# Two transformer blocks with FFNs, Fourier/latent mixing and sparse attention

A Trainium2 kernel in raw Bass, and a series of changes to it. Each change is traced through the code, then its result is given.

SP streams weight tiles into two `raw` slots, and Pool's `split` turns each tile into a high part `w_hi` and a remainder `w_lo`, so that PE forms each product from three matmuls. ACT runs the activations, squares and roots, while DVE does norms, modulation, gating and residual adds on `xT`. The weight ring is ordered by `raw_in`, `hi_done`, `split_done` and `tile_used`. Each FFN half loops over gate/up or up tiles into `ps` banks 0 to 3, builds `g_hi` and `g_lo`, and then runs the down products into the same four banks. All cross-engine order is explicit, through counting semaphores such as `f["silu"]`, `f["hid"]`, `f3["relu"]` and `f3["sq"]`.

## The inputs

The reference program's inputs, by name, type and shape:

~~~text
x: float32 [1, 512, 1024]
c: float32 [1, 1024]
positions: int32 [1, 512]
ada_w: float32 [1, 1024, 9216]
ada_b: float32 [1, 9216]
ffn1_norm: float32 [1, 1024]
ffn1_w_gate: float32 [1, 1024, 2816]
ffn1_w_up: float32 [1, 1024, 2816]
ffn1_w_down: float32 [1, 2816, 1024]
mix_norm: float32 [1, 1024]
w_in: float32 [1, 1024, 3232]
q_norm: float32 [1, 384]
w_q_up: float32 [1, 384, 768]
kv_norm: float32 [1, 256]
w_kv_up: float32 [1, 256, 1024]
w_fourier_out: float32 [1, 512, 1024]
w_mla_out: float32 [1, 512, 1024]
w_out: float32 [1, 1024, 1024]
ffn2_norm: float32 [1, 1024]
ffn2_w_gate: float32 [1, 1024, 2816]
ffn2_w_up: float32 [1, 1024, 2816]
ffn2_w_down: float32 [1, 2816, 1024]
final_norm: float32 [1024]
c_2: float32 [1, 1024]
positions_2: int32 [1, 512]
w_ada_2: float32 [1, 1024, 6144]
b_ada_2: float32 [1, 6144]
g_pre_mix_2: float32 [1, 1024]
g_post_mix_2: float32 [1, 1024]
g_pre_ffn_2: float32 [1, 1024]
g_post_ffn_2: float32 [1, 1024]
w_in_2: float32 [1, 1024, 2268]
cmp_pe_k_2: float32 [1, 32, 64]
cmp_pe_v_2: float32 [1, 32, 64]
cmp_w1_k_2: float32 [1, 2048, 128]
cmp_w2_k_2: float32 [1, 128, 64]
cmp_w1_v_2: float32 [1, 2048, 128]
cmp_w2_v_2: float32 [1, 128, 64]
w_out_2: float32 [1, 1024, 1024]
w_up_2: float32 [1, 1024, 4096]
w_down_2: float32 [1, 4096, 1024]
~~~

## The kernel

This version passes the check below. Parts that the changes do not touch are left out, as marked.

~~~python
from contextlib import ExitStack
import numpy as np
import concourse.bass as bass
from concourse import mybir
F32 = mybir.dt.float32
F32R = mybir.dt.float32r
I32 = mybir.dt.int32
ALU = mybir.AluOpType
ACT = mybir.ActivationFunctionType
AX = mybir.AxisListType.X
P = 128
D = 1024
T = 512
NC = D // P
NQ = T // P
D_FF = 2816
D_FF_2 = 4096
FOURIER, Q_RANK, KV_RANK, ROPE_1 = 512, 384, 256, 32
MLA_HEADS, NOPE, V_DIM = 8, 64, 64
QK = NOPE + ROPE_1
NSA_HEADS, NSA_KV, HD = 8, 2, 64
IDX_HEADS = 4
CMP_LEN, CMP_STRIDE = 32, 16
N_CMP = (T - CMP_LEN) // CMP_STRIDE + 1
TOPK = min(256, T // 4)
NEG = -1e30
TAKEN = -3e38
EPS = 1e-6
SLOT = 2048
N_VEC = 18
IN_Q = FOURIER
IN_KV = IN_Q + Q_RANK
IN_KR = IN_KV + KV_RANK
IN_GATE = IN_KR + ROPE_1
I2 = dict(qn=0, kc=512, vc=640, ks=768, vs=896, kw=1024, vw=1152, gl=1280, qd=1304, kd=1816, vd=1880,
          qi=1944, ki=2200, wi=2264)
ITERS = (6, 5)
FFN_TILES = 2 * sum(ITERS) + 16
W_FFN1 = 0
W_MIX = W_FFN1 + FFN_TILES
W_DFT_D = W_MIX + 5
W_DFT_S = W_DFT_D + 1
W_FO = W_DFT_S + 2
W_QUP = W_FO + 2
W_KVUP = W_QUP + 2
W_GATE = W_KVUP + 1
W_MLA = W_GATE + 8
W_OUT = W_MLA + 2
W_FFN2 = W_OUT + 4
W_IN2 = W_FFN2 + FFN_TILES
W_CMP = W_IN2 + 11
W_OUT2 = W_CMP + 4
W_FFN3 = W_OUT2 + 4
N_TILES = W_FFN3 + 32
ADA_1 = 9 * D // 256
ADA_STEPS = ADA_1 + 6 * D // 256
ADA_START = 8
K_ID, K_R64, K_R96, K_CAUSAL, K_CADD, K_CMUL, K_FREQ = 0, 128, 256, 352, 864, 992, 1120
K_COLS = 1122
V_FFN1, V_MIX, V_FFN2, V_FINAL, V_QN, V_KVN, V_ADA1 = 0, 8, 16, 24, 32, 35, 37
V_ADA2, V_PREMIX, V_POSTMIX, V_PREFFN, V_POSTFFN = 128, 176, 184, 192, 200
V_PE = 256
A_FFN1, A_MIX, A_FFN2, A_PREMIX, A_POSTMIX, A_PREFFN, A_POSTFFN, A_G1, A_G3 = range(0, 72, 8)
X_INIT, X_F1A, X_F1B, X_MIX, X_F2A, X_F2B, X_FINAL, X_ATT, X_END = range(0, 72, 8)
def constants():
# ... lines 66 to 82 left out
    k[NOPE:QK, K_FREQ] = np.tile(f1.astype(np.float32), 2)
    f2 = (10000.0 ** (-np.arange(32) / 32)).astype(np.float32)
    k[:, K_FREQ + 1] = np.tile(f2, 4)
# ... lines 86 to 91 left out
def build(nc, a, out, debug=None):
# ... lines 93 to 95 left out
    def place(name, shape, dt=F32, at=None):
        n = 4 * int(np.prod(shape[1:]))
        if at is None:
            at = used[0]
            used[0] += -(-n // 32) * 32
        return nc.alloc_sbuf_tensor_at(name, shape, dt, offset=at)
    def sem(name):
        return ctx.enter_context(nc.semaphore(name))
    raw = place("raw", [P, 2, SLOT])
    w_hi = place("w_hi", [P, 2, SLOT], F32R)
    w_lo = place("w_lo", [P, 2, SLOT], F32R)
    xT = place("xT", [P, NC, T])
    h_hi = place("h_hi", [P, NC, T], F32R)
    h_lo = place("h_lo", [P, NC, T], F32R)
    kst = place("kst", [P, K_COLS])
    ones = place("ones", [P, P])
    vec = place("vec", [P, 320])
    mod = place("mod", [P, 120])
    fac = place("fac", [P, 72])
    cT = place("cT", [P, 2, NC])
    eps = place("eps", [P, 2])
    rb = place("rb", [P, T])
    sq_sum = place("sq_sum", [P, T])
    std = place("std", [P, T])
    tt = place("tt", [P, 2, T])
    sq = place("sq", [P, 2, T])
    arena = used[0]
    end = nc.sbuf_usable_end
    KB = 1024
    def at(kb):
        assert arena + kb * KB <= end, kb
        return int(arena + kb * KB)
    x_nat = place("x_nat", [P, NQ, D], at=at(0))
    vnat = place("vnat", [P, 3, P], at=at(16))
    pe_nat = place("pe_nat", [32, 2, P], at=at(18))
    g_hi = place("g_hi", [P, 16, T], F32R, at=at(0))
    g_lo = place("g_lo", [P, 16, T], F32R, at=at(32))
# ... lines 133 to 183 left out
    ki = place("ki", [P, T], at=at(84.5))
    relu = place("relu", [P, 2, T], at=at(86.5))
    small2 = place("small2", [P, 64], at=at(90.5))
    y2 = place("y2", [P, NC, T], at=at(64))
# ... lines 188 to 192 left out
    ps = ctx.enter_context(nc.psum_tensor("ps", [P, 8, 512], F32))
    B_ADA, B_NORM, B_NORM2 = 4, 5, 6
    raw_in = [sem("raw_in0"), sem("raw_in1")]
    hi_done = sem("hi_done")
    split_done = sem("split_done")
    tile_used = sem("tile_used")
    x_in, kst_in, vec_in, pos_in, w2_in = sem("x_in"), sem("kst_in"), sem("vec_in"), sem("pos_in"), sem("w2_in")
    set_up = sem("set_up")
    x_tr, vec_tr, vec_ready, c_ready = sem("x_tr"), sem("vec_tr"), sem("vec_ready"), sem("c_ready")
    ada_in = [sem("ada_in0"), sem("ada_in1")]
    ada_summed, ada_mm, mod_read, fac_ready = sem("ada_summed"), sem("ada_mm"), sem("mod_read"), sem("fac_ready")
    dve_step, act_step, pool_step = sem("dve_step"), sem("act_step"), sem("pool_step")
    x_ready, y_ready = sem("x_ready"), sem("y_ready")
    n_sq, n_acc, n_sum, n_std, n_rb = (sem(f"norm_{s}") for s in ("sq", "acc", "sum", "std", "rb"))
    l_sq, l_acc, l_sum, l_std, l_rb = (sem(f"lat_{s}") for s in ("sq", "acc", "sum", "std", "rb"))
    h_t, h_hi_done, h_lo_done = sem("h_t"), sem("h_hi_done"), sem("h_lo_done")
    l_t, l_hi_done, l_lo_done = sem("l_t"), sem("l_hi_done"), sem("l_lo_done")
    ffn = [{s: sem(f"ffn{i}_{s}") for s in ("gu", "silu", "hid", "down")} for i in (1, 2)]
    f3 = {s: sem(f"ffn3_{s}") for s in ("up", "relu", "sq", "hid", "down")}
    win_mm, win_hi, win_free = sem("win_mm"), sem("win_hi"), sem("win_free")
# ... lines 213 to 229 left out
    def w2d(w):
        return w.rearrange("o (k p) m -> p (o k) m", p=P)
    def tile_plan():
        t = {}
        w_in, w_in2 = w2d(a["w_in"]), w2d(a["w_in_2"])
        def whole(src):
            return [(src, 0, src.shape[2], 0)], src.shape[1], src.shape[2]
        for j, (c0, n) in enumerate(((IN_Q, 256), (IN_Q + 256, 256), (IN_KV + P, P + ROPE_1), (0, 256), (256, 256))):
# ... lines 238 to 250 left out
        def parts(*names):
            loads, c = [], 0
            for name, n in names:
                first = I2[name] if isinstance(name, str) else I2[name[0]] + name[1]
                loads.append((w_in2[:, :, first:first + n], c, n, 0))
                c += n
            return loads, NC, c
# ... lines 258 to 280 left out
    def slot(t, n, kc, cols):
        return t[:, n % 2, 0:kc * cols].rearrange("p (k c) -> p k c", c=cols)
    def ffn_tiles(i):
        w = (W_FFN1, W_FFN2)[i]
        gate_w, up_w, down_w = (w2d(a[f"ffn{i + 1}_w_{s}"]) for s in ("gate", "up", "down"))
        halves, it0 = [], 0
        for iters in ITERS:
            halves.append((w, it0, iters))
            w += 2 * iters + 8
            it0 += iters
        return halves, gate_w, up_w, down_w
    def signal(ins, s, i, per, tiles=1):
        ins.then_inc(tile_used, tiles) if i % per == per - 1 else ins.then_inc(s, 1)
    def wait_product(eng, s, i, per, n0, tiles=1, before=0):
        if i % per == per - 1:
            eng.wait_ge(tile_used, n0 + (i // per + 1) * tiles)
        else:
            eng.wait_ge(s, before + i // per * (per - 1) + i % per + 1)
    ROT2 = [(W_IN2 + j, c) for j in (0, 1, 4, 5) for c in (0, 1)] + [(W_IN2 + 6, 0)]
    ROT2 += [(W_IN2 + j, c) for j in (7, 8, 9, 10) for c in (0, 1)]
    def wait_rot2(eng, i):
        if ROT2[i][1]:
            eng.wait_ge(tile_used, ROT2[i][0] + 1)
        else:
            eng.wait_ge(rp_mm, 6 + sum(1 - last for _, last in ROT2[:i + 1]))
    @block.sync
    def _(sp):
        sp.dma_start(kst[:], a["kst"]).then_inc(kst_in, 16)
        x_rows = a["x"].rearrange("o (c p) d -> p (o c) d", p=P)
        sp.dma_start(x_nat[:], x_rows).then_inc(x_in, 16)
        def ada_rows(s):
            w, c = (a["ada_w"], 256 * s) if s < ADA_1 else (a["w_ada_2"], 256 * (s - ADA_1))
            return w.rearrange("o (p j) n -> p (o j) n", j=NC), c
        def load_ada(s):
            w, c = ada_rows(s)
            if s >= 2:
                sp.wait_ge(ada_summed, s - 1)
            sp.dma_start(ada[:, s % 2], w[:, :, c:c + 256]).then_inc(ada_in[s % 2], 16)
        def load_tile(n):
            loads, kc, cols = plan[n]
            sp.wait_ge(split_done, n - 1)
            for src, c0, m, p0 in loads:
                sp.dma_start(slot(raw, n, kc, cols)[p0:p0 + src.shape[0], :, c0:c0 + m], src).then_inc(raw_in[n % 2], 16)
        def load_gu(n0, i, w, it0, u, first=False):
            if not first:
                sp.wait_ge(split_done, n0 + 2 * i + u - 1)
            src = w[:, :, bass.ds((i + it0) * 256, 256)]
            sp.dma_start(slot(raw, n0 + u, NC, 256), src).then_inc(raw_in[(n0 + u) % 2], 16)
        def load_down(n0, w, k0, kc, j, u):
            n = n0 + 2 * j + u
            sp.wait_ge(split_done, n - 1)
            sp.dma_start(slot(raw, n, kc, 256), w[:, k0 + u * kc:k0 + u * kc + kc, 256 * j:256 * j + 256]).then_inc(raw_in[n % 2], 16)
        for i in range(2):
            halves, gate_w, up_w, down_w = ffn_tiles(i)
            for half, (n0, it0, iters) in enumerate(halves):
                i0 = 0
                s0 = (ADA_START, ADA_START + 16, 38, 50)[2 * i + half]
                if n0 == 0:
# ... lines 339 to 344 left out
                    i0 = 1
                with sp.Fori(i0, iters) as it:
                    for u, w in enumerate((gate_w, up_w)):
                        load_gu(n0, it, w, it0, u)
                    for u in range(2):
                        s = s0 + u
                        w, c = ada_rows(s)
                        sp.wait_ge(ada_summed, it * 2 + (s - 1))
                        sp.dma_start(ada[:, s % 2], w[:, :, bass.ds(it * 512 + c, 256)]).then_inc(ada_in[s % 2], 16)
                kc = iters
                for j in range(4):
                    for u in range(2):
                        load_down(n0 + 2 * iters, down_w, 2 * it0, kc, j, u)
                    if i == 0 and j % 2 == 0:
                        for u in range(2):
                            load_ada(s0 + 2 * iters + j + u)
            if i == 0:
                for n in range(W_MIX, W_FFN2):
                    load_tile(n)
            else:
                for n in range(W_IN2, W_FFN3):
                    load_tile(n)
                    if n == W_CMP:
                        for j, name in enumerate(("cmp_w2_k_2", "cmp_w2_k_2", "cmp_w2_v_2")):
                            sp.wait_ge(split_done, n)
                            sp.dma_start(w2sb[:, j, :], a[name].rearrange("o p d -> p (o d)")).then_inc(w2_in, 16)
        up_w, down_w = w2d(a["w_up_2"]), w2d(a["w_down_2"])
        for half in range(2):
            n0 = W_FFN3 + 16 * half
            with sp.Fori(0, 4) as it:
                for u in range(2):
                    sp.wait_ge(split_done, it * 2 + (n0 + u - 1))
                    src = up_w[:, :, bass.ds(it * 512 + (2048 * half + 256 * u), 256)]
                    sp.dma_start(slot(raw, n0 + u, NC, 256), src).then_inc(raw_in[(n0 + u) % 2], 16)
            for j in range(4):
                for u in range(2):
                    load_down(n0 + 8, down_w, 16 * half, NC, j, u)
        for m in range(NC):
            sp.wait_ge(out_ev, m + 1)
            sp.dma_start(out.rearrange("o (c p) d -> p (o c) d", p=P)[:, :, P * m:P * m + P],
                         o_nat[:, :, P * m:P * m + P]).then_inc(out_done, 16)
        sp.wait_ge(out_done, 16 * NC)
    @block.gpsimd
    def _(pool):
        def split(n, kc, cols, i=0, per=0, first=False, rows=P):
            size = kc * cols
            src, hi, lo = (t[0:rows, n % 2, 0:size] for t in (raw, w_hi, w_lo))
            pool.wait_ge(raw_in[n % 2], i * (8 * per) + arrived[n])
            if not first:
                pool.wait_ge(tile_used, i * per + (n - 1))
            pool.tensor_tensor(hi[:, 0:8], src[:, 0:8], ones[:, 0:8], ALU.mult)
            hi_rest, src_rest = hi[:, 8:size], src[:, 8:size]
            pool.tensor_scalar(hi_rest, src_rest, 1.0, 1.0, ALU.mult, ALU.mult).then_inc(hi_done, 1)
            pool.wait_ge(hi_done, i * per + (n + 1))
            pool.tensor_tensor(lo, src, hi.bitcast(F32), ALU.subtract).then_inc(split_done, 1)
        def split_down(n0, kc):
            with pool.Fori(0, 4) as j:
                for u in range(2):
                    split(n0 + u, kc, 256, j, 2)
        for i in range(2):
            for n0, it0, iters in ffn_tiles(i)[0]:
                if n0 == 0:
                    pool.wait_ge(set_up, 1)
                    split(0, NC, 256, first=True)
                    split(1, NC, 256, first=True)
                with pool.Fori(1 if n0 == 0 else 0, iters) as it:
                    for u in range(2):
                        split(n0 + u, NC, 256, it, 2)
                split_down(n0 + 2 * iters, iters)
            for n in range(W_MIX, W_FFN2) if i == 0 else range(W_IN2, W_FFN3):
                split(n, *plan[n][1:])
        for half in range(2):
            n0 = W_FFN3 + 16 * half
            with pool.Fori(0, 4) as it:
                for u in range(2):
                    split(n0 + u, NC, 256, it, 2)
            split_down(n0 + 8, NC)
    def mla_units():
        return [dict(q=(lambda h, qc: q_all[:, h, P * qc:P * qc + P]), k=(lambda h, n: k_all[:, h, 0:n]), h=h,
                     width=lambda qc: T, mask=None, gate=None, scale=QK ** -0.5,
                     v=(lambda h, c: v_all[:, c, V_DIM * h:V_DIM * h + V_DIM]), causal=False,
                     first=True, last=True) for h in range(MLA_HEADS)]
    def half_of(t, h, c=None):
        r = HD * (h % 2)
        return t[r:r + HD] if c is None else t[r:r + HD, c]
    def causal_mask(qc):
        return kst[:, K_CAUSAL + T - P * (qc + 1):K_CAUSAL + T]
    SCORE_AT = [None, 0, 256, 640]
    def dsa_mask(qc):
        return causal_mask(0) if qc == 0 else score[:, SCORE_AT[qc]:SCORE_AT[qc] + P * (qc + 1)]
    def block2_units():
        units = []
        for h in range(NSA_HEADS):
            g = h // (NSA_HEADS // NSA_KV)
            for b, k in enumerate((ks, kw)):
                units.append(dict(
                    q=(lambda h, qc: half_of(qn, h, h // 2)[:, P * qc:P * qc + P]),
# ... lines 442 to 453 left out
    ATT = [dict(units=mla_units(), t0=0, u0=0, c0=0, pt=pt1, p=p1, small=small1),
           dict(units=block2_units(), t0=4 * MLA_HEADS, u0=MLA_HEADS, c0=4, pt=pt2, p=p2, small=small2)]
    B_S, B_T, B_O = (0, 1, 2), (3, 5), (6, 7)
    def pairs_done(units, u):
        return sum(x["last"] and x["h"] % 2 == 1 for x in units[:u + 1])
    @block.tensor
    def _(pe):
        def mm3(o, wh, wl, xh, xl, start, stop):
            pe.matmul(o, wh, xh, start=start, stop=False)
            pe.matmul(o, wh, xl, start=False, stop=False)
            return pe.matmul(o, wl, xh, start=False, stop=stop)
        def group(o, n, kc, cols, c0, m, xh, xl, k0=0, start=True, stop=True):
            wh, wl = slot(w_hi, n, kc, cols), slot(w_lo, n, kc, cols)
            for k in range(kc):
                last = mm3(o, wh[:, k, c0:c0 + m], wl[:, k, c0:c0 + m], xh[:, k0 + k], xl[:, k0 + k],
                           start and k == 0, stop and k == kc - 1)
            return last
        def norm_sum(i):
            pe.wait_ge(n_acc, 8 * i + 8)
            if i:
                pe.wait_ge(n_std, i)
            pe.matmul(ps[:, B_NORM], ones[:], sq_sum[:], start=True, stop=True).then_inc(n_sum, 1)
        def ada_mm_step(s, i=0, per=0, col=None):
            pe.wait_ge(ada_summed, i * per + (s + 1))
            for half in range(2):
                c = 2 * s + half
                o = ps[:, B_ADA, c:c + 1] if per == 0 else ps[:, B_ADA, bass.ds(i * (2 * per) + c, 1)]
                last = pe.matmul(o, ada_sum[:, s % 2, P * half:P * half + P], ones[:, 0:1], start=True, stop=True)
            last.then_inc(ada_mm, 1)
        pe.wait_ge(kst_in, 16)
        pe.wait_ge(x_in, 16)
        for m in range(NC):
# ... lines 486 to 495 left out
        last.then_inc(vec_tr, 1)
        pe.wait_ge(set_up, 1)
        norm_sum(0)
        for s in range(ADA_START):
            ada_mm_step(s)
        def run_ffn(i):
            f = ffn[i]
            halves = ffn_tiles(i)[0]
            pe.wait_ge(h_lo_done, (8, 24)[i])
            for half, (n0, it0, iters) in enumerate(halves):
                s0 = (ADA_START, ADA_START + 16, 38, 50)[2 * i + half]
                x0 = ((X_F1A, X_F1B), (X_F2A, X_F2B))[i][half]
                if half:
                    pe.wait_ge(x_ready, x0)
                pe.wait_ge(mod_read, (1, 2, 3, 3)[2 * i + half])
                with pe.Fori(0, iters) as it:
                    for u in range(2):
                        pe.wait_ge(split_done, it * 2 + (n0 + u + 1))
                        pe.wait_ge((f["silu"], f["hid"])[u], it * 2 + 2 * it0)
                        for m in range(2):
                            last = group(ps[:, 2 * u + m], n0 + u, NC, 256, P * m, P, h_hi, h_lo)
                            if m == 0:
                                last.then_inc(f["gu"], 1)
                        last.then_inc(tile_used, 1)
                    for u in range(2):
                        ada_mm_step(s0 + u, it, 2)
                pe.wait_ge(f["hid"], 2 * (it0 + iters))
                if i == 0:
                    pe.wait_ge(mod_read, 2)
                n1 = n0 + 2 * iters
                with pe.Fori(0, 2) as jj:
                    for jo in range(2):
                        pe.wait_ge(x_ready, jj * 4 + (x0 + 2 * jo - 2))
                        for u in range(2):
                            n = n1 + 2 * jo + u
                            pe.wait_ge(split_done, jj * 4 + (n + 1))
                            for m in range(2):
                                last = group(ps[:, 2 * jo + m], n, iters, 256, P * m, P, g_hi, g_lo,
                                             k0=iters * u, start=u == 0, stop=u == 1)
                            last.then_inc(tile_used, 1)
                    if i == 0:
                        for u in range(2):
                            ada_mm_step(s0 + 2 * iters + u, jj, 2)
        run_ffn(0)
        norm_sum(1)
        pe.wait_ge(h_lo_done, 16)
        def win_group(g, n, kc, cols, c0, m, xh, xl):
            if g >= 4:
                pe.wait_ge(win_free, g - 3)
            return group(ps[0:m, g % 4], n, kc, cols, c0, m, xh, xl)
        g = 0
        for j, outs in enumerate((((0, P), (P, P)), ((0, P), (P, P)), ((0, P), (64, QK)), ((0, P), (P, P)), ((0, P), (P, P)))):
            n = W_MIX + j
            pe.wait_ge(split_done, n + 1)
            for c0, m in outs:
                last = win_group(g, n, NC, plan[n][2], c0, m, h_hi, h_lo)
                signal(last, win_mm, g, 2)
                g += 1
        for i, (b, s) in enumerate(((B_NORM, sq_sum), (B_NORM2, sq_sum2))):
            pe.wait_ge(l_acc, (3, 5)[i])
            pe.matmul(ps[:, b], ones[:], s[:], start=True, stop=True).then_inc(l_sum, 1)
        n = W_DFT_D
        pe.wait_ge(split_done, n + 1)
# ... lines 559 to 588 left out
        pe.wait_ge(l_lo_done, 5)
        def rot(r, lhs, rows, src):
            pe.wait_ge(rp_raw, r + 1)
            if r >= 2:
                pe.wait_ge(rp_out, r - 1)
            pe.matmul(ps[0:rows, 2 + r % 2], lhs, src[0:rows, r % 2], start=True, stop=True).then_inc(rp_rot, 1)
        R96 = kst[0:QK, K_R96:K_R96 + QK]
        for r in range(10):
# ... lines 597 to 702 left out
        def flush():
            if pend[0] is not None:
                rot(9 + pend[0], R64, P, rp_raw2)
                pend[0] = None
        def proj(n, half):
            i = 9 + r[0]
            pe.wait_ge(rp_raw, i - 1)
            signal(group(ps[:, i % 2], n, NC, 256, P * half, P, h_hi, h_lo), rp_mm, half, 2)
            flush()
            pend[0] = r[0]
            r[0] += 1
        def next_tile(n):
            pe.wait_ge(split_done, n + 1)
# ... lines 716 to 805 left out
            if i % 2 == 0:
                next_tile(n)
            if i >= 4:
                pe.wait_ge(y_ready, i - 3)
            signal(group(ps[:, i % 4], n, NC, 256, P * (i % 2), P, h_hi, h_lo), wo2_mm, i, 2)
        norm_sum(5)
        norm_sum(6)
        pe.wait_ge(h_lo_done, 40)
        for half in range(2):
            n0 = W_FFN3 + 16 * half
            if half:
                pe.wait_ge(y_ready, 16)
            with pe.Fori(0, 4) as it:
                for u in range(2):
                    pe.wait_ge(split_done, it * 2 + (n0 + u + 1))
                    pe.wait_ge(f3["relu"], it * 4 + (16 * half - 2 + 2 * u if half or u else 0))
                    for m in range(2):
                        last = group(ps[:, 2 * u + m], n0 + u, NC, 256, P * m, P, h_hi, h_lo)
                        if m == 0:
                            last.then_inc(f3["up"], 1)
                    last.then_inc(tile_used, 1)
            pe.wait_ge(f3["hid"], 16 * half + 16)
            n1 = n0 + 8
            with pe.Fori(0, 2) as jj:
                for jo in range(2):
                    pe.wait_ge(y_ready, jj * 4 + (8 * half + 8 + 2 * jo - 2))
                    for u in range(2):
                        n = n1 + 2 * jo + u
                        pe.wait_ge(split_done, jj * 4 + (n + 1))
                        for m in range(2):
                            last = group(ps[:, 2 * jo + m], n, NC, 256, P * m, P, g_hi, g_lo,
                                         k0=8 * u, start=u == 0, stop=u == 1)
                        last.then_inc(tile_used, 1)
        norm_sum(7)
        for m in range(NC):
            pe.wait_ge(x_ready, X_END + m + 1)
            if m >= 4:
# ... lines 843 to 845 left out
            last.then_inc(out_tr, 1)
    def norm_squares(act, i, ready, first, src):
        for m in range(NC):
            act.wait_ge(ready, first + m + 1)
            if 8 * i + m >= 2:
                act.wait_ge(n_acc, 8 * i + m - 1)
            act.activation(sq[:, m % 2], src[:, m], ACT.Square).then_inc(n_sq, 1)
    def norm_root(act, i):
        act.wait_ge(n_sum, i + 1)
        if i:
            act.wait_ge(n_rb, i)
        act.activation(std[:], ps[:, B_NORM], ACT.Sqrt, scale=1.0 / D, bias=eps[:, 0:1]).then_inc(n_std, 1)
    def mod_high(act, i, shift):
        for m in range(NC):
            act.wait_ge(h_t, 8 * i + m + 1)
            act.activation(h_hi[:, m], tt[:, m % 2], ACT.Identity, bias=mod[:, shift + m:shift + m + 1]).then_inc(h_hi_done, 1)
    @block.scalar
    def _(act):
        def step(ins):
            steps[0] += 1
            ins.then_inc(act_step, 1)
            act.wait_ge(act_step, steps[0])
        steps = [0]
        def rows(v, lo, n, r, c=0):
            src = v.rearrange("o (m p) -> (o m) p", p=P) if len(v.shape) == 2 else v.rearrange("(m p) -> m p", p=P)
            act.dma_start(vnat[r:r + n, c, :], src[lo:lo + n]).then_inc(vec_in, 16)
        for j, name in enumerate(("c", "c_2")):
            act.dma_start(cT[:, j, :], a[name].rearrange("o (p j) -> p (o j)", j=NC)).then_inc(vec_in, 16)
        for name, n, r in (("ffn1_norm", 8, V_FFN1), ("mix_norm", 8, V_MIX), ("ffn2_norm", 8, V_FFN2),
                           ("final_norm", 8, V_FINAL), ("q_norm", 3, V_QN), ("kv_norm", 2, V_KVN), ("ada_b", 72, V_ADA1)):
            rows(a[name], 0, n, r)
        for name, n, r in (("b_ada_2", 48, V_ADA2), ("g_pre_mix_2", 8, V_PREMIX), ("g_post_mix_2", 8, V_POSTMIX),
                           ("g_pre_ffn_2", 8, V_PREFFN), ("g_post_ffn_2", 8, V_POSTFFN)):
            rows(a[name], 0, n, r - P, 1)
        for j, name in enumerate(("cmp_pe_k_2", "cmp_pe_v_2")):
            for u in range(2):
                act.dma_start(pe_nat[:, j, HD * u:HD * u + HD], a[name].rearrange("o l d -> (o l) d")).then_inc(vec_in, 16)
        act.wait_ge(vec_in, 16 * N_VEC)
        act.activation(cT[:, 0, :], cT[:, 0, :], ACT.Silu).then_inc(c_ready, 1)
        act.wait_ge(set_up, 1)
        norm_squares(act, 0, x_ready, X_INIT, xT)
        norm_root(act, 0)
        mod_high(act, 0, 0)
        def run_ffn(i):
            f = ffn[i]
            for half, (n0, it0, iters) in enumerate(ffn_tiles(i)[0]):
                with act.Fori(0, iters) as it:
                    for m in range(2):
                        act.wait_ge(f["gu"], it * 2 + (2 * it0 + 1)) if m == 0 else act.wait_ge(tile_used, it * 2 + (n0 + 1))
                        act.wait_ge(f["hid"], it * 2 + 2 * it0)
                        act.activation(sg[:, m], ps[:, m], ACT.Silu).then_inc(f["silu"], 1)
            norm_squares(act, (1, 3)[i], x_ready, (X_F1B, X_F2B)[i], xT)
        run_ffn(0)
        norm_root(act, 1)
        mod_high(act, 1, 24)
        for j in range(5):
            act.wait_ge(win_free, j + 1)
            act.wait_ge(l_acc, j - 1) if j >= 2 else act.wait_ge(n_acc, 16)
            act.activation(sq[:, j % 2], lat[:, j], ACT.Square).then_inc(l_sq, 1)
        for j in range(4):
            wait_product(act, win_mm, 6 + j, 2, W_MIX)
            act.copy(u_hi[:, j], ps[:, (6 + j) % 4]).then_inc(win_hi, 1)
        for i, (b, dst, n) in enumerate(((B_NORM, std, Q_RANK), (B_NORM2, rb, KV_RANK))):
            act.wait_ge(l_sum, i + 1)
            act.wait_ge(h_lo_done, 16)
# ... lines 911 to 919 left out
        for j in range(4):
            g = 18 + j
            wait_product(act, win_mm, j, 4, W_DFT_S, tiles=2, before=12)
            act.copy(u_hi[:, j], ps[:, g % 4]).then_inc(win_hi, 1)
        def sines(tab, src):
            b = src
            act.wait_ge(ang, 2 * b + 1)
            act.activation(tab[:, 0], tt[:, 0], ACT.Sin, scale=0.5).then_inc(sin_done, 1)
            act.wait_ge(ang, 2 * b + 2)
            act.activation(tab[:, 1], tt[:, 1], ACT.Sin, scale=-0.5, bias=eps[:, 1:2]).then_inc(sin_done, 1)
# ... lines 930 to 947 left out
        def attention(att, oh, first_chunk):
# ... lines 949 to 951 left out
            def exps(t):
# ... lines 953 to 955 left out
                if t >= 3:
                    act.wait_ge(at_tr, t0 + t - 2)
                src = ps[:, B_S[t % 3], 0:w] if x["mask"] is None else p[:, t % 3, 0:w]
                act.activation(p[:, t % 3, 0:w], src, ACT.Exp, bias=small[:, 8 + t % 8:9 + t % 8], scale=x["scale"],
                               accum_out=small[:, 16 + t % 8:17 + t % 8]).then_inc(at_exp, 1)
            def turn(t):
# ... lines 962 to 969 left out
            def out_high(u):
                x = units[u]
                if x["last"] and x["h"] % 2:
                    act.wait_ge(at_pv, u0 + u + 1)
                    pair = pairs_done(units, u) - 1
                    act.copy(oh[:, pair], ps[:, B_O[pair % 2]]).then_inc(o_hi_done, 1)
# ... lines 976 to 1000 left out
        def raw_copy(i):
            wait_rot2(act, i)
            act.wait_ge(rp_out, 9 + i - 1)
            act.copy(rp_raw2[:, (9 + i) % 2], ps[:, (9 + i) % 2]).then_inc(rp_raw, 1)
# ... lines 1005 to 1009 left out
        for j in range(12):
# ... lines 1011 to 1013 left out
            w = P * (2 + j // 4)
            act.activation(relu[:, j % 2, 0:w], ps[:, 6 + j % 2, 0:w], ACT.Relu).then_inc(ix_relu, 1)
        for i in range(4, 9):
            raw_copy(i)
# ... lines 1018 to 1039 left out
            act.wait_ge(cm_tr, qc + 1)
            act.copy(ptc[:, :, P * qc:P * qc + P],
                     ps[:, 3 * (qc % 2), 0:2 * P].rearrange("p (g q) -> p g q", g=2)).then_inc(cm_ev, 1)
        attention(ATT[1], h_hi, 0)
        norm_squares(act, 5, y_ready, 0, y2)
        norm_root(act, 5)
        norm_squares(act, 6, x_ready, X_ATT, xT)
        norm_root(act, 6)
        mod_high(act, 4, 72 + 24)
        for half in range(2):
            n0 = W_FFN3 + 16 * half
            with act.Fori(0, 4) as it:
                for j in range(4):
                    u, m = j // 2, j % 2
                    act.wait_ge(f3["up"], it * 2 + (8 * half + u + 1)) if m == 0 else act.wait_ge(tile_used, it * 2 + (n0 + u + 1))
                    act.wait_ge(f3["sq"], it * 4 + 16 * half)
                    act.activation(sg3[:, j], ps[:, j], ACT.Relu).then_inc(f3["relu"], 1)
        norm_squares(act, 7, y_ready, 16, y2)
        norm_root(act, 7)
    @block.vector
    def _(dve):
        count = [0]
        def step(ins):
            count[0] = count[0] + 1
            ins.then_inc(dve_step, 1)
            dve.wait_ge(dve_step, count[0])
        def column(t, c):
            return t[:, c:c + 1]
        step(dve.memset(eps[:, 0:1], EPS))
        step(dve.memset(eps[:, 1:2], float(np.pi / 2)))
        dve.memset(ones[:], 1.0).then_inc(set_up, 1)
        def norm_add(i, m):
            dve.wait_ge(n_sq, 8 * i + m + 1)
            if m == 0:
                if i:
                    dve.wait_ge(n_sum, i)
                    dve.wait_ge(n_acc, 8 * i)
                dve.tensor_copy(sq_sum[:], sq[:, 0]).then_inc(n_acc, 1)
            else:
                dve.wait_ge(n_acc, 8 * i + m)
                dve.tensor_tensor(sq_sum[:], sq_sum[:], sq[:, m % 2], ALU.add).then_inc(n_acc, 1)
        def norm_inverse(i):
            dve.wait_ge(n_std, i + 1)
            dve.reciprocal(rb[:], std[:]).then_inc(n_rb, 1)
            dve.wait_ge(n_rb, i + 1)
        def chunks_then_add(i, chunk):
            for m in range(NC + 1):
                if m < NC:
                    chunk(m)
                if m >= 1:
                    norm_add(i, m - 1)
# ... lines 1091 to 1103 left out
        def ada_step(s, i=0, per=0):
            b = s % 2
            c = 0 if s < ADA_1 else 1
            dve.wait_ge(ada_in[b], i * (8 * per) + 16 * (s // 2 + 1))
            if s >= 2:
                dve.wait_ge(ada_mm, i * per + (s - 1))
            step(dve.tensor_scalar(ada_sum[:, b], ada[:, b, 0], cT[:, c, 0:1], None, ALU.mult))
            for j in range(1, NC):
                ins = dve.scalar_tensor_tensor(ada_sum[:, b], ada[:, b, j], cT[:, c, j:j + 1], ada_sum[:, b],
                                               ALU.mult, ALU.add)
                if j < NC - 1:
                    step(ins)
            ins.then_inc(ada_summed, 1)
        def copy_x(m):
            dve.wait_ge(x_tr, m + 1)
            dve.tensor_copy(xT[:, m], ps[:, m % 4]).then_inc(x_ready, 1)
        chunks_then_add(0, copy_x)
        dve.wait_ge(vec_tr, 1)
        for lo, hi in ((0, 109), (128, 208), (256, 320)):
            ins = dve.tensor_copy(vec[:, lo:hi], ps[:, B_NORM2, lo:hi])
        step(ins)
        norm_inverse(0)
        dve.wait_ge(c_ready, 1)
        for s in range(ADA_START):
            ada_step(s)
        def read_mod(lo, hi, bias, steps_done):
            dve.wait_ge(ada_mm, steps_done)
            dve.tensor_tensor(mod[:, lo:hi], ps[:, B_ADA, lo:hi], vec[:, bias:bias + hi - lo], ALU.add).then_inc(mod_read, 1)
            reads[0] += 1
            dve.wait_ge(mod_read, reads[0])
        reads = [0]
        def gained(dst, scale_at, gain):
            step(dve.scalar_tensor_tensor(fac[:, dst:dst + 8], mod[:, scale_at:scale_at + 8], 1.0, vec[:, gain:gain + 8],
                                          ALU.add, ALU.mult))
        read_mod(0, 16, V_ADA1, ADA_START)
        gained(A_FFN1, 8, V_FFN1)
        modulated(0, A_FFN1, 0)
        def add_product(bank, m, factor):
            dve.scalar_tensor_tensor(xT[:, m], ps[:, bank], column(fac, factor + m), xT[:, m],
                                     ALU.mult, ALU.add).then_inc(x_ready, 1)
        def run_ffn(i):
            f = ffn[i]
            for half, (n0, it0, iters) in enumerate(ffn_tiles(i)[0]):
                s0 = (ADA_START, ADA_START + 16, 38, 50)[2 * i + half]
                start = count[0]
                per = 14 + 4
                with dve.Fori(0, iters) as it:
                    count[0] = it * per + start
                    for u in range(2):
                        ada_step(s0 + u, it, 2)
                    for m in range(2):
                        dve.wait_ge(f["silu"], it * 2 + (2 * it0 + m + 1))
                        dve.wait_ge(f["gu"], it * 2 + (2 * it0 + 2)) if m == 0 else dve.wait_ge(tile_used, it * 2 + (n0 + 2))
                        k = 2 * it + m
                        dve.wait_ge(f["hid"], it * 2 + (2 * it0 + m))
                        step(dve.tensor_tensor(tt[:, m], sg[:, m], ps[:, 2 + m], ALU.mult))
                        step(dve.tensor_copy(g_hi[:, bass.ds(k, 1)], tt[:, m:m + 1]))
                        dve.tensor_tensor(g_lo[:, bass.ds(k, 1)], tt[:, m:m + 1], g_hi[:, bass.ds(k, 1)].bitcast(F32),
                                          ALU.subtract).then_inc(f["hid"], 1)
                count[0] = start + per * iters
                if i == 0 and half == 0:
                    read_mod(16, 40, V_ADA1 + 16, ADA_START + 12)
                    step(dve.tensor_scalar(fac[:, A_G1:A_G1 + 8], mod[:, 16:24], 0.5, None, ALU.mult))
                x0 = ((X_F1A, X_F1B), (X_F2A, X_F2B))[i][half]
                n1 = n0 + 2 * iters
                def down(m):
                    if i == 0 and m % 4 == 0:
                        for u in range(2):
                            ada_step(s0 + 2 * iters + m // 2 + u)
                    dve.wait_ge(tile_used, n1 + 2 * (m // 2) + 2)
                    add_product(m % 4, m, (A_G1, A_G3)[i])
                if half == 0:
                    for m in range(NC):
                        down(m)
                    dve.wait_ge(x_ready, x0 + 8)
                else:
                    chunks_then_add((1, 3)[i], down)
# ... lines 1181 to 1192 left out
        for j in range(5):
            dve.wait_ge(l_sq, j + 1)
            s = sq_sum if j < 3 else sq_sum2
            if j in (0, 3):
                dve.wait_ge(n_sum, 2)
                dve.tensor_copy(s[:], sq[:, j % 2]).then_inc(l_acc, 1)
            else:
                dve.wait_ge(l_acc, j)
                dve.tensor_tensor(s[:], s[:], sq[:, j % 2], ALU.add).then_inc(l_acc, 1)
        for j in range(4):
            dve.wait_ge(win_hi, j + 1)
            dve.tensor_tensor(u_lo[:, j], ps[:, (6 + j) % 4], u_hi[:, j].bitcast(F32), ALU.subtract).then_inc(win_free, 1)
        for i, dst in enumerate((std, rb)):
            dve.wait_ge(l_std, i + 1)
            dve.reciprocal(dst[:], dst[:]).then_inc(l_rb, 1)
# ... lines 1208 to 1252 left out
        angles(0, pos1[:], tab1)
        def rotate(r, rows, src, tab, dst):
            dve.wait_ge(rp_raw, r + 1)
            dve.wait_ge(rp_out, r)
# ... lines 1257 to 1266 left out
        ROUNDS = TOPK // 8
# ... lines 1268 to 1340 left out
        def mix_out(m):
            wait_product(dve, wo_mm, m, 2, W_OUT)
            dve.scalar_tensor_tensor(xT[:, m], ps[:, m % 4], column(mod, 40 + m), xT[:, m],
                                     ALU.mult, ALU.add).then_inc(x_ready, 1)
# ... lines 1345 to 1354 left out
        def final_norm(m):
            dve.scalar_tensor_tensor(xT[:, m], xT[:, m], column(vec, V_FINAL + m), rb[:],
                                     ALU.mult, ALU.mult).then_inc(x_ready, 1)
# ... lines 1358 to 1366 left out
        def rotate2(i, dst):
            rotate(9 + i, P, rp_raw2, tab2, dst)
# ... lines 1369 to 1379 left out
        for j in range(12):
# ... lines 1381 to 1384 left out
            if h == 0:
                dve.tensor_scalar(s, relu[:, j % 2, 0:w], wsc[:, qc, 0:1], None, ALU.mult).then_inc(ix_acc, 1)
            else:
                dve.wait_ge(ix_acc, j)
                dve.scalar_tensor_tensor(s, relu[:, j % 2, 0:w], wsc[:, qc, h:h + 1], s, ALU.mult, ALU.add).then_inc(ix_acc, 1)
            if h == 3:
                dve.wait_ge(ix_acc, j + 1)
# ... lines 1392 to 1394 left out
        rotate2(8, kc[:, 0:T])
        for i, (t, c) in enumerate(((ks, 0), (ks, 1), (kw, 0), (kw, 1))):
            rotate2(9 + i, t[:, c])
        def blocks(j):
            src = (kc, vc)[j]
            if j:
                dve.wait_ge(vc_ev, 1)
            dve.wait_ge(rp_out, 9 + 9)
            v = src[:].rearrange("p (a b) -> p b a", b=CMP_STRIDE)
            for c in range(2):
                pe_col = vec[:, V_PE + 32 * j + 16 * c:V_PE + 32 * j + 16 * c + 16].unsqueeze(2).broadcast_to([P, 16, 32])
                dve.tensor_tensor(tt[:, c].rearrange("p (l n) -> p l n", n=32), v[:, :, c:c + 32], pe_col,
                                  ALU.add).then_inc(blk_t, 1)
        def blocks_low(j):
            dve.wait_ge(blk_t, 2 * j + 2)
            dve.wait_ge(blk_hi_done, j + 1)
            dve.tensor_tensor(blk_lo[:, j].rearrange("p l n -> p (l n)"), tt[:].rearrange("p a b -> p (a b)"),
                              blk_hi[:, j].rearrange("p l n -> p (l n)").bitcast(F32), ALU.subtract).then_inc(blk_lo_done, 1)
            dve.wait_ge(blk_lo_done, j + 1)
# ... lines 1414 to 1426 left out
        def per_head(col, qc):
            return c8[:, col, :].unsqueeze(2).broadcast_to([P, 8, 32])
        def mask8(first, qc):
            return kst[:, first + 32 * qc:first + 32 * qc + 32].unsqueeze(1).broadcast_to([P, 8, 32])
        def heads(t):
            return t.rearrange("p (h n) -> p h n", n=32)
# ... lines 1433 to 1459 left out
        def out2(m):
            wait_product(dve, wo2_mm, m, 2, W_OUT2)
            dve.tensor_copy(y2[:, m], ps[:, m % 4]).then_inc(y_ready, 1)
        def add_normed(factor, first):
            def chunk(m):
                if m:
                    dve.wait_ge(x_ready, first + m)
                step(dve.scalar_tensor_tensor(tt[:, m % 2], y2[:, m], column(fac, factor + m), rb[:], ALU.mult, ALU.mult))
                dve.tensor_tensor(xT[:, m], xT[:, m], tt[:, m % 2], ALU.add).then_inc(x_ready, 1)
            return chunk
        chunks_then_add(5, out2)
        norm_inverse(5)
        dve.wait_ge(y_ready, 8)
        chunks_then_add(6, add_normed(A_POSTMIX, X_ATT))
        norm_inverse(6)
        modulated(4, A_PREFFN, 72 + 24)
        for half in range(2):
            n0 = W_FFN3 + 16 * half
            start = count[0]
            with dve.Fori(0, 4) as it:
                count[0] = it * 4 + start
                for j in range(4):
                    k = 4 * it + j
                    dve.wait_ge(f3["relu"], it * 4 + (16 * half + j + 1))
                    dve.wait_ge(f3["hid"], it * 4 + (16 * half + j))
                    dve.tensor_tensor(tt[:, j % 2], sg3[:, j], sg3[:, j], ALU.mult).then_inc(f3["sq"], 1)
                    dve.wait_ge(f3["sq"], it * 4 + (16 * half + j + 1))
                    step(dve.tensor_copy(g_hi[:, bass.ds(k, 1)], tt[:, j % 2:j % 2 + 1]))
                    dve.tensor_tensor(g_lo[:, bass.ds(k, 1)], tt[:, j % 2:j % 2 + 1], g_hi[:, bass.ds(k, 1)].bitcast(F32),
                                      ALU.subtract).then_inc(f3["hid"], 1)
            count[0] = start + 16
            n1 = n0 + 8
            def down(m):
                dve.wait_ge(tile_used, n1 + 2 * (m // 2) + 2)
                if half == 0:
                    dve.tensor_copy(y2[:, m], ps[:, m % 4]).then_inc(y_ready, 1)
                else:
                    dve.tensor_tensor(y2[:, m], y2[:, m], ps[:, m % 4], ALU.add).then_inc(y_ready, 1)
            if half == 0:
                for m in range(NC):
                    down(m)
                dve.wait_ge(y_ready, 16)
# ... lines 1502 to 1505 left out
        def turned(m):
            dve.wait_ge(out_tr, m + 1)
            dve.tensor_copy(o_nat[:, :, P * m:P * m + P],
                            ps[:, m % 4].rearrange("p (c d) -> p c d", c=NQ)).then_inc(out_ev, 1)
# ... lines 1510 to 1515 left out
def make(nc, arrays):
    handles = {name: nc.dram_tensor(f"in_{name}", list(v.shape), mybir.dt.from_np(v.dtype), kind="ExternalInput").ap()
               for name, v in arrays.items()}
    out = nc.dram_tensor("out_x", [1, T, D], F32, kind="ExternalOutput").ap()
    build(nc, handles, out)
# ... lines 1521 to 1530 left out
~~~

## The check

Each version is built for the chip and then run in the instruction-level simulator with its race detector on. The run must end, and the outputs must be finite and agree with the reference within bounds. A version can fail by a data race (a PSUM bank conflict among them), a semaphore race, a deadlock, NaN or inf, wrong values, a read of memory that it has not written, or a refusal by the build. The simulator fills memory that was never written with NaN and refuses most reads of bytes that still belong to an earlier tile.

## Change 1, to the kernel above

~~~diff
--- before.py
+++ after.py
@@ -26,6 +26,7 @@
 NEG = -1e30
 TAKEN = -3e38
 EPS = 1e-6
+START = 3
 SLOT = 2048
 N_VEC = 18
 IN_Q = FOURIER
@@ -114,6 +115,7 @@
     fac = place("fac", [P, 72])
     cT = place("cT", [P, 2, NC])
     eps = place("eps", [P, 2])
+    free = place("free", [P, 8])
     rb = place("rb", [P, T])
     sq_sum = place("sq_sum", [P, T])
     std = place("std", [P, T])
@@ -511,7 +513,7 @@
                 with pe.Fori(0, iters) as it:
                     for u in range(2):
                         pe.wait_ge(split_done, it * 2 + (n0 + u + 1))
-                        pe.wait_ge((f["silu"], f["hid"])[u], it * 2 + 2 * it0)
+                        pe.wait_ge((f["silu"], f["hid"])[u], it * 2 + (2 * it0 + START))
                         for m in range(2):
                             last = group(ps[:, 2 * u + m], n0 + u, NC, 256, P * m, P, h_hi, h_lo)
                             if m == 0:
@@ -519,7 +521,7 @@
                         last.then_inc(tile_used, 1)
                     for u in range(2):
                         ada_mm_step(s0 + u, it, 2)
-                pe.wait_ge(f["hid"], 2 * (it0 + iters))
+                pe.wait_ge(f["hid"], 2 * (it0 + iters) + START)
                 if i == 0:
                     pe.wait_ge(mod_read, 2)
                 n1 = n0 + 2 * iters
@@ -818,13 +820,13 @@
             with pe.Fori(0, 4) as it:
                 for u in range(2):
                     pe.wait_ge(split_done, it * 2 + (n0 + u + 1))
-                    pe.wait_ge(f3["relu"], it * 4 + (16 * half - 2 + 2 * u if half or u else 0))
+                    pe.wait_ge(f3["relu"], it * 4 + (16 * half - 2 + 2 * u + START))
                     for m in range(2):
                         last = group(ps[:, 2 * u + m], n0 + u, NC, 256, P * m, P, h_hi, h_lo)
                         if m == 0:
                             last.then_inc(f3["up"], 1)
                     last.then_inc(tile_used, 1)
-            pe.wait_ge(f3["hid"], 16 * half + 16)
+            pe.wait_ge(f3["hid"], 16 * half + 16 + START)
             n1 = n0 + 8
             with pe.Fori(0, 2) as jj:
                 for jo in range(2):
@@ -892,7 +894,7 @@
                 with act.Fori(0, iters) as it:
                     for m in range(2):
                         act.wait_ge(f["gu"], it * 2 + (2 * it0 + 1)) if m == 0 else act.wait_ge(tile_used, it * 2 + (n0 + 1))
-                        act.wait_ge(f["hid"], it * 2 + 2 * it0)
+                        act.wait_ge(f["hid"], it * 2 + (2 * it0 + START))
                         act.activation(sg[:, m], ps[:, m], ACT.Silu).then_inc(f["silu"], 1)
             norm_squares(act, (1, 3)[i], x_ready, (X_F1B, X_F2B)[i], xT)
         run_ffn(0)
@@ -1052,7 +1054,7 @@
                 for j in range(4):
                     u, m = j // 2, j % 2
                     act.wait_ge(f3["up"], it * 2 + (8 * half + u + 1)) if m == 0 else act.wait_ge(tile_used, it * 2 + (n0 + u + 1))
-                    act.wait_ge(f3["sq"], it * 4 + 16 * half)
+                    act.wait_ge(f3["sq"], it * 4 + (16 * half + START))
                     act.activation(sg3[:, j], ps[:, j], ACT.Relu).then_inc(f3["relu"], 1)
         norm_squares(act, 7, y_ready, 16, y2)
         norm_root(act, 7)
@@ -1068,6 +1070,8 @@
         step(dve.memset(eps[:, 0:1], EPS))
         step(dve.memset(eps[:, 1:2], float(np.pi / 2)))
         dve.memset(ones[:], 1.0).then_inc(set_up, 1)
+        for k, s in enumerate([f[name] for f in ffn for name in ("silu", "hid")] + [f3[name] for name in ("relu", "sq", "hid")]):
+            dve.memset(free[:, k:k + 1], 0.0).then_inc(s, START)
         def norm_add(i, m):
             dve.wait_ge(n_sq, 8 * i + m + 1)
             if m == 0:
@@ -1152,10 +1156,10 @@
                     for u in range(2):
                         ada_step(s0 + u, it, 2)
                     for m in range(2):
-                        dve.wait_ge(f["silu"], it * 2 + (2 * it0 + m + 1))
+                        dve.wait_ge(f["silu"], it * 2 + (2 * it0 + m + 1 + START))
                         dve.wait_ge(f["gu"], it * 2 + (2 * it0 + 2)) if m == 0 else dve.wait_ge(tile_used, it * 2 + (n0 + 2))
                         k = 2 * it + m
-                        dve.wait_ge(f["hid"], it * 2 + (2 * it0 + m))
+                        dve.wait_ge(f["hid"], it * 2 + (2 * it0 + m + START))
                         step(dve.tensor_tensor(tt[:, m], sg[:, m], ps[:, 2 + m], ALU.mult))
                         step(dve.tensor_copy(g_hi[:, bass.ds(k, 1)], tt[:, m:m + 1]))
                         dve.tensor_tensor(g_lo[:, bass.ds(k, 1)], tt[:, m:m + 1], g_hi[:, bass.ds(k, 1)].bitcast(F32),
@@ -1480,10 +1484,10 @@
                 count[0] = it * 4 + start
                 for j in range(4):
                     k = 4 * it + j
-                    dve.wait_ge(f3["relu"], it * 4 + (16 * half + j + 1))
-                    dve.wait_ge(f3["hid"], it * 4 + (16 * half + j))
+                    dve.wait_ge(f3["relu"], it * 4 + (16 * half + j + 1 + START))
+                    dve.wait_ge(f3["hid"], it * 4 + (16 * half + j + START))
                     dve.tensor_tensor(tt[:, j % 2], sg3[:, j], sg3[:, j], ALU.mult).then_inc(f3["sq"], 1)
-                    dve.wait_ge(f3["sq"], it * 4 + (16 * half + j + 1))
+                    dve.wait_ge(f3["sq"], it * 4 + (16 * half + j + 1 + START))
                     step(dve.tensor_copy(g_hi[:, bass.ds(k, 1)], tt[:, j % 2:j % 2 + 1]))
                     dve.tensor_tensor(g_lo[:, bass.ds(k, 1)], tt[:, j % 2:j % 2 + 1], g_hi[:, bass.ds(k, 1)].bitcast(F32),
                                       ALU.subtract).then_inc(f3["hid"], 1)
~~~

The change has DVE raise the `silu`, `hid`, `relu` and `sq` semaphores by `START` through memsets of `free`, and adds `START` to their waits. Two things are to be checked: whether every wait, including PE's `f3["relu"]` wait without its conditional, still stands for the products its buffers need, and whether each `START` increment is ordered before every other engine's increment of the same semaphore.

In `run_ffn`, PE's `u = 0` groups overwrite banks 0 and 1, which the Silus read, and wait for `it * 2 + (2 * it0 + START)`: 3 plus two Silus per earlier trip. `u = 1` does the same with `hid` for banks 2 and 3, and the ACT, DVE and closing PE waits gain the same 3. The `f3["relu"]` wait now stands for `4 * it - 2` Relus at `u = 0`, through the last reader of banks 0 and 1, and `4 * it` at `u = 1`, through the last reader of banks 2 and 3. On the first trip the thresholds are 1 and 3, met by 3; in half 1 `y_ready` at 16 also guards the banks. In half 0 the `u = 0` wait used to ask for all `4 * it` Relus; the two that it no longer covers read banks 2 and 3, so every wait still covers what its buffers need.

`hid` and `sq` are raised by DVE alone. ACT's first `silu` increment follows `f["gu"]` at 1, which PE raises only after `silu` reached 3, a value no Silu has yet contributed to. Its first `relu` increment follows `f3["up"]` at 1, behind PE's wait for `relu` at 1. The seven memsets wait on nothing and write separate columns of `free`. Each `START` comes first.

Verdict: it passes the check.

Result: the version passed the check.

## Change 2, on top of change 1

~~~diff
--- before.py
+++ after.py
@@ -521,7 +521,7 @@
                         last.then_inc(tile_used, 1)
                     for u in range(2):
                         ada_mm_step(s0 + u, it, 2)
-                pe.wait_ge(f["hid"], 2 * (it0 + iters) + START)
+                pe.wait_ge(f["hid"], 2 * (it0 + iters))
                 if i == 0:
                     pe.wait_ge(mod_read, 2)
                 n1 = n0 + 2 * iters
~~~

The change takes `START` out of PE's wait on `f["hid"]` between the gate/up loop and the down products of `run_ffn`. Two things are to be checked: whether in both halves the last writes of `g_hi` and `g_lo` are ordered before the down groups read them, and whether DVE has finished reading `ps` banks 2 and 3 before the down groups overwrite them.

The count of `f["hid"]` runs 3 ahead of DVE's `g_lo` writes. In half 0 the bare threshold is 12, and PE's loop had already passed 13. There, in the first FFN (`i == 0`), `pe.wait_ge(mod_read, 2)` follows, raised by `read_mod(16, 40, V_ADA1 + 16, ADA_START + 12)`, queued behind DVE's loop and its waits for all twelve Silus. In half 1 `mod_read` is 2 already; the threshold is 22, while trip 4 waited for 8 + 12 + 3 = 23. So only 20 of 22 writes are certain: `g_hi` and `g_lo` blocks 8 and 9 are unordered, and so are DVE's last reads of banks 2 and 3.

Another access breaks first. The first down matmul reads block 0 and writes bank 0. ACT's Silu with `m = 0` in trip 4, the 21st, reads bank 0. PE last waited for `f["silu"]` at 23, which is 20 Silus. `ada_summed` of trip 4 precedes DVE's Silu waits, and `x_ready` at 14 and `split_done` say nothing of ACT. The matmul can hit the bank during the read, which the Trainium skill's PSUM page calls a collision.

Verdict: it fails with a data race.

Result: the version failed with a data race.

~~~text
PsumBankConflict: PSUM bank conflict (core 0): PE WRITE(ps) and the earlier Activation READ(ps) both use PSUM bank 0, partitions 0-31, and nothing orders them: the earlier instruction is Activation instruction #57 and engine PE is only synchronized with Activation instructions through #56. Two engines may not access one 2048-byte PSUM bank within the same 32-partition quadrant at the same time, reads included and whether or not their bytes overlap (here partitions 0-127 on Activation and 0-127 on PE): the bank is one single-ported RAM per partition and the hardware does not arbitrate. On trn2 the NEFF runs to completion and NRT reports TRAINIUM_NC_ERROR_TYPE_PSUM_COLLISION (NRT_EXEC_COMPLETED_WITH_ERR, code 1004), a colliding read can return corrupted data and a colliding Activation or DVE write is mostly dropped; measured for every pairing of a PE write, an Activation read or write and a DVE read or write in one block, clean across quadrants and across banks. Order the two with a semaphore wait, or put them on different banks. (neuron-cc's scheduler fences such pairs, in a pass concourse does not run; Tile serializes the accesses to each PSUM bank.)
[cut]
~~~

## Change 3, on top of change 1

~~~diff
--- before.py
+++ after.py
@@ -1054,7 +1054,7 @@
                 for j in range(4):
                     u, m = j // 2, j % 2
                     act.wait_ge(f3["up"], it * 2 + (8 * half + u + 1)) if m == 0 else act.wait_ge(tile_used, it * 2 + (n0 + u + 1))
-                    act.wait_ge(f3["sq"], it * 4 + (16 * half + START))
+                    act.wait_ge(f3["sq"], it * 4 + 16 * half)
                     act.activation(sg3[:, j], ps[:, j], ACT.Relu).then_inc(f3["relu"], 1)
         norm_squares(act, 7, y_ready, 16, y2)
         norm_root(act, 7)
~~~

The change takes `START` out of ACT's wait on `f3["sq"]` before each `Relu` into `sg3`. Two things are to be checked: whether DVE's square of `sg3[:, j]` from the previous iteration is finished before ACT rewrites that slot, and whether the first `Relu` writes of the second half come after the last squares of the first half.

`f3["sq"]` starts at 3 from the memset, so ACT's threshold `it * 4 + 16 * half` now stands for three fewer squares than the number it names. In half 0, trip 1, it is 4: the 3 plus one square, that of `j = 0` in trip 0. The Relu for `j = 0` may then rewrite `sg3[:, 0]`. The Relu for `j = 1` waits for the same 4, yet `sg3[:, 1]` is read by the second square, which brings the count to 5. Its other wait is `tile_used`, raised by PE; PE's loop waits only for `split_done` and `f3["relu"]`, neither of which DVE raises after the start. ACT can overwrite `sg3[:, 1]` while DVE squares it, and `j = 2` and `j = 3` are open in the same way.

The second half starts safely. Before the down products PE waits for `f3["hid"]` at 16 + 3, and each `hid` increment follows DVE's own wait for its square. ACT's first Relu there needs `f3["up"]` at 9, which PE raises later. The first break is inside the first half, at trip 1.

Verdict: it fails with a data race.

Result: the version failed with a data race.

~~~text
RaceCondition: Single-core race (core 0)
WRITE(sg3_128) without proper synchronization with prior op READ(sg3_128) which is DVE instruction #1850, but this WRITE is only synchronized with DVE instructions through #1847.
Prior Instruction I-12243 : DVE TensorTensor wait:S[ffn3_hid]>=R[DVE_tmp_12218] out=[dt.float32@tt_66_set+512:[[1024, 128], [1, 512]]] in=[dt.float32@sg3_128_set+512:[[2048, 128], [1, 512]], dt.float32@sg3_128_set+512:[[2048, 128], [1, 512]]] op=AluOpType.mult  update:S[ffn3_sq]++1
Current Instruction I-8773 : ACT Activation wait:S[ffn3_sq]>=R[Activation_tmp_8765] out=[dt.float32@sg3_128_set+512:[[2048, 128], [1, 512]]] in=[dt.float32@ps_set+512:[[4096, 128], [1, 512]], 0, 1, 0] func=ActivationFunctionType.Relu  update:S[ffn3_relu]++1
~~~

## Change 4, on top of change 1

~~~diff
--- before.py
+++ after.py
@@ -894,7 +894,7 @@
                 with act.Fori(0, iters) as it:
                     for m in range(2):
                         act.wait_ge(f["gu"], it * 2 + (2 * it0 + 1)) if m == 0 else act.wait_ge(tile_used, it * 2 + (n0 + 1))
-                        act.wait_ge(f["hid"], it * 2 + (2 * it0 + START))
+                        act.wait_ge(f["hid"], it * 2 + 2 * it0)
                         act.activation(sg[:, m], ps[:, m], ACT.Silu).then_inc(f["silu"], 1)
             norm_squares(act, (1, 3)[i], x_ready, (X_F1B, X_F2B)[i], xT)
         run_ffn(0)
~~~

The change takes `START` out of ACT's wait on `f["hid"]` before each `Silu` into `sg` in `run_ffn`. Two things are to be checked: whether ACT's increments of `f["silu"]` stay ordered behind DVE's `START` increment of it, and whether DVE's multiply that reads `sg[:, m]` in one iteration is finished before ACT rewrites `sg[:, m]` in the next.

ACT's first Silu waits for `f["gu"]` at 1. PE raises it at the end of its first `u = 0` group (`m = 0`), which began only once `f["silu"]` had reached `START`, and with no Silu run that 3 can come only from DVE's memset. ACT's increments of `silu` therefore stay behind DVE's, and the first place holds.

At trip 1 of half 0, ACT's wait on `f["hid"]` asks for 2. The memset alone gave 3, so this wait asks for nothing that DVE does in trip 0. The Silu for `m = 0` then writes `sg[:, 0]`, which DVE's `tt[:, m]` multiply of trip 0 reads. ACT's other wait is `f["gu"]` at 3, from PE's first `u = 0` group of trip 1. Behind that group PE had waited for `silu` at 5, ACT's own work; for `hid` at 3, the memset; and for `ada_summed` of trip 0, raised by `ada_step`, which DVE runs ahead of the multiply. No line places the multiply before the Silu, so ACT can replace the gate values while DVE reads them.

Verdict: it fails with a data race.

Result: the version failed with a data race.

~~~text
RaceCondition: Single-core race (core 0)
WRITE(sg_73) without proper synchronization with prior op READ(sg_73) which is DVE instruction #129, but this WRITE is only synchronized with DVE instructions through #128.
Prior Instruction I-9171 : DVE TensorTensor wait:S[ffn1_hid]>=R[DVE_tmp_9168] out=[dt.float32@tt_66_set:[[1024, 128], [1, 512]]] in=[dt.float32@sg_73_set:[[1024, 128], [1, 512]], dt.float32@ps_set+1024:[[4096, 128], [1, 512]]] op=AluOpType.mult  update:S[dve_step]++1
Current Instruction I-7385 : ACT Activation wait:S[ffn1_hid]>=R[Activation_tmp_7379] out=[dt.float32@sg_73_set:[[1024, 128], [1, 512]]] in=[dt.float32@ps_set:[[4096, 128], [1, 512]], 0, 1, 0] func=ActivationFunctionType.Silu  update:S[ffn1_silu]++1
~~~
